# A change to a kernel

A Trainium2 kernel in Tile. Each change is traced through the code before it is run; then its result is given, and at the end why.

## The inputs

From the reference program:

~~~python
D_MODEL = 1024
BATCH = 1
SEQ = 512
DEPTH = 2
MIX_WIDTH = D_MODEL
N_GROUPS = 4
GROUP_WIDTH = MIX_WIDTH // N_GROUPS
EPS = 1e-6
ROPE_THETA = 10000.0
MLA_HEADS = 4
MLA_NOPE = 64
MLA_ROPE = 32
MLA_V = GROUP_WIDTH // MLA_HEADS
MLA_Q_LORA = 256
MLA_KV_LORA = 128
ATTN_BLOCK = 128
SG_HEADS = 4
SG_CHUNK = 128
SG_HALF = GROUP_WIDTH
HG_HEADS = 4
HG_KEY = 128
HG_VAL = GROUP_WIDTH // HG_HEADS
HG_CHUNK = 64
RET_HEADS = 4
RET_QK = 64
RET_V = GROUP_WIDTH // RET_HEADS
RET_CHUNK = 128
D_FF = 2816
PLE_DIM = 256
IN_SPLITS = (MLA_Q_LORA, MLA_KV_LORA, MLA_ROPE,
             SG_HALF, SG_HALF,
             HG_HEADS * HG_KEY, HG_HEADS * HG_KEY, HG_HEADS * HG_VAL, HG_HEADS * HG_VAL,
             RET_HEADS * RET_QK, RET_HEADS * RET_QK, RET_HEADS * RET_V, RET_HEADS * RET_V)
IN_WIDTH = sum(IN_SPLITS)
kernel_name = 'hybrid_parallel_mla_sgu_hgrn2_retention_macaron'
_first_inputs = setup_inputs
_narrow_inputs = setup_inputs
~~~

The reference program's inputs, by name, type and shape:

~~~text
x: float32 [1, 512, 1024]
p: float32 [2, 1, 512, 256]
positions: int32 [1, 512]
ffn1_norm: float32 [2, 1024]
ffn1_w_gate: float32 [2, 1024, 2816]
ffn1_w_up: float32 [2, 1024, 2816]
ffn1_w_down: float32 [2, 2816, 1024]
mix_norm: float32 [2, 1024]
w_in: float32 [2, 1024, 3488]
mla_q_norm: float32 [2, 256]
mla_w_uq: float32 [2, 256, 384]
mla_kv_norm: float32 [2, 128]
mla_w_ukv: float32 [2, 128, 512]
sg_ln: float32 [2, 256]
sg_w_s: float32 [2, 4, 128, 128]
sg_b_s: float32 [2, 4, 128]
hg_lb_logits: float32 [2, 512]
hg_norm: float32 [2, 256]
ret_norm: float32 [2, 256]
w_out: float32 [2, 1024, 1024]
ffn2_norm: float32 [2, 1024]
ffn2_w_gate: float32 [2, 1024, 2816]
ffn2_w_up: float32 [2, 1024, 2816]
ffn2_w_down: float32 [2, 2816, 1024]
ple_norm: float32 [2, 1024]
ple_w_proj: float32 [2, 256, 1024]
ple_w_gate: float32 [2, 1024, 1024]
final_norm: float32 [1024]
~~~

## The kernel

This version passes the check below.

~~~python
import math
from contextlib import ExitStack
import numpy as np
import concourse.bass as bass
import concourse.tile as tile
from concourse import mybir
from concourse._compat import with_exitstack
F32 = mybir.dt.float32
F32R = mybir.dt.float32r
BF16 = mybir.dt.bfloat16
I32 = mybir.dt.int32
U8 = mybir.dt.uint8
AF = mybir.ActivationFunctionType
ALU = mybir.AluOpType
AX = mybir.AxisListType
P = 128
D = 1024
T = 512
L = 2
FF = 2816
KD = D // P
NF = FF // P
NFH = NF // 2
NB = T // P
PLE = 256
EPS = 1e-6
HS = 4
HV = 64
RET_QK = 64
RET_CHUNK = 128
MLA_SCALE = (64 + 32) ** -0.5
MAGIC = 12582912.0
TWO_PI = 2.0 * math.pi
C1 = 6.28125
C2 = float(np.float32(math.floor((TWO_PI - C1) * 2**20) / 2**20))
C3 = float(np.float32(TWO_PI - C1 - C2))
PI_LO = float(np.nextafter(np.float32(math.pi), np.float32(0.0)))
V_MIX, V_FFN1, V_FFN2, V_PLE, V_FINAL = 1, 0, 2, 3, 8
C_MLA = 9 * KD
C_LB = C_MLA + 3 * L
C_HG = C_LB + 4 * L
C_RET = C_HG + 2 * L
NCOL = C_RET + 2 * L
PARTS = (8, 7, 7)
WB = 1024
K_ID, K_CAUS, K_D32, K_TOP = 7, 7 + P, 7 + 2 * P, 7 + 2 * P + 32
K_NEG, K_LEV = K_TOP, K_TOP + P
K_ALL = K_LEV + 5 * 32
@with_exitstack
def trunk(ctx, tc, xT, pT, pos, wgu, wdn, winT, winN, wout, wpg, wpp, wmla,
          sgw, sgb, vecs, rows, cst, dec, out):
    nc = tc.nc
    pe, act, dve, pool = nc.tensor, nc.scalar, nc.vector, nc.gpsimd
    cp = ctx.enter_context(tc.tile_pool(name="const", bufs=1))
    hp = ctx.enter_context(tc.tile_pool(name="resid", bufs=1))
    up = ctx.enter_context(tc.tile_pool(name="units", bufs=1))
    wp = ctx.enter_context(tc.tile_pool(name="weights", bufs=1))
    tp = ctx.enter_context(tc.tile_pool(name="temps", bufs=1))
    sp = ctx.enter_context(tc.tile_pool(name="small", bufs=1))
    pp = ctx.enter_context(tc.tile_pool(name="psum", bufs=1, space=bass.MemoryType.PSUM))
    uid = [0]
    def nm(s):
        uid[0] += 1
        return f"{s}{uid[0]}"
    def unit(dt=F32, shape=(P, 2, T), name="u"):
        return up.tile(list(shape), dt, tag="u", bufs=24, name=nm(name))
    def t2(shape=(P, T), dt=F32, name="t"):
        return tp.tile(list(shape), dt, tag="t", bufs=6, name=nm(name))
    def stile(name="st"):
        return tp.tile([P, 10, P], F32, tag="st", bufs=4, name=nm(name))
    def small(cols, name="s"):
        return sp.tile([P, cols], F32, tag="s", bufs=10, name=nm(name))
    def dense(name="d"):
        return pp.tile([P, T], F32, tag="d", bufs=4, name=nm(name))
    def mps(name="m"):
        return pp.tile([P, T], F32, tag="m", bufs=4, name=nm(name))
    urgent = lambda: tc.high_priority(offset=6000)
    h = [hp.tile([P, T], F32, name=f"h{k}") for k in range(KD)]
    vec = cp.tile([P, NCOL], F32, name="vec")
    cs = cp.tile([P, K_TOP], F32, name="cs")
    ident = cs[:, K_ID:K_ID + P]
    caus = cs[:, K_CAUS:K_CAUS + P]
    mk = cp.tile([P, 5, 32], U8, name="mk")
    onesr = cp.tile([P, P], F32R, name="onesr")
    pool.memset(onesr.bitcast(F32), 1.0)
    blk = cp.tile([P, P], F32, name="blk")
    pool.memset(blk, 0.0)
    for p0 in (0, HV):
        pool.memset(blk[p0:p0 + HV, p0:p0 + HV], 1.0 / HV)
    idb = cp.tile([P, P], BF16, name="idb")
    negb = cp.tile([P, P], BF16, name="negb")
    def gain(i, k):
        return vec[:, i * KD + k:i * KD + k + 1]
    def load(src, cols=WB):
        raw = wp.tile([P, WB], F32, tag="raw", bufs=2, name=nm("wr"))
        nc.sync.dma_start(out=raw[:, :cols], in_=src)
        return raw
    def parts(raw, cols=WB, keep=False):
        if keep:
            hi, lo = (unit(F32R, (P, WB), name="wk") for _ in range(2))
        else:
            hi = wp.tile([P, WB], F32R, tag="whi", bufs=3, name=nm("wh"))
            lo = wp.tile([P, WB], F32R, tag="wlo", bufs=3, name=nm("wl"))
        act.copy(hi[:, :cols], raw[:, :cols])
        dve.tensor_tensor(lo[:, :cols], raw[:, :cols], hi[:, :cols].bitcast(F32), op=ALU.subtract)
        return hi, lo
    def weights(src, cols=WB, keep=False):
        with urgent():
            return parts(load(src, cols), cols, keep)
    def mm3(o, a, b, start, stop):
        i = pe.matmul(o, lhsT=a[0], rhs=b[0], start=start, stop=False)
        pe.matmul(o, lhsT=a[0], rhs=b[1], start=False, stop=False)
        pe.matmul(o, lhsT=a[1], rhs=b[0], start=False, stop=stop)
        return i
    def after(i, earlier):
        tc.add_manual_dep(getattr(i, "ins", i), getattr(earlier, "ins", earlier).name,
                          mybir.DependencyInfo(mybir.DependencyClass.NoSync, mybir.DependencyReason.SCHED_ONLY),
                          reason="slots in turn")
    def inturn(i, earlier):
        if earlier is not None:
            after(i, earlier)
        return i
    def wpart(w, c0, n=P):
        return w[0][:, c0:c0 + n], w[1][:, c0:c0 + n]
    def xpart(x, c0=0, n=T):
        return x[:, 0, c0:c0 + n], x[:, 1, c0:c0 + n]
    def split(src, g=None, name="x"):
        x = unit(F32R, name=name)
        if g is None:
            act.copy(x[:, 0], src)
            dve.tensor_tensor(x[:, 1], src, x[:, 0].bitcast(F32), op=ALU.subtract)
        else:
            act.activation(x[:, 0], src, AF.Copy, scale=g)
            dve.scalar_tensor_tensor(x[:, 1], src, g, x[:, 0].bitcast(F32), op0=ALU.mult, op1=ALU.subtract)
        return x
    def rsqrt(src, n):
        v, r, t = small(n), small(n), small(n)
        dve.tensor_scalar(v, src, EPS, None, op0=ALU.add)
        return newton(v, r, t)
    def newton(v, r, t):
        dve.tensor_scalar(r.bitcast(I32), v.bitcast(I32), -0.5, 1597463007.0, op0=ALU.mult, op1=ALU.add)
        for _ in range(3):
            newton_step(v, r, t)
        return r
    def newton_step(v, r, t):
        dve.tensor_tensor(t, r, r, op=ALU.mult)
        dve.scalar_tensor_tensor(t, t, -0.5, v, op0=ALU.mult, op1=ALU.mult)
        dve.scalar_tensor_tensor(r, t, 1.5, r, op0=ALU.add, op1=ALU.mult)
    def row_rsqrt(acc, n, last=None, v=None):
        a = [t2(dt=F32R, name="ac") for _ in range(2)]
        act.copy(a[0], acc)
        dve.tensor_tensor(a[1], acc, a[0].bitcast(F32), op=ALU.subtract)
        q = mps("ms")
        for i in range(2):
            pe.matmul(q, lhsT=onesr, rhs=a[i], start=i == 0, stop=i == 1)
        return ln_rsqrt(q, n, tp.tile([P, T], F32, tag="r", bufs=3, name=nm("r")), last,
                        v is not None and (v, t2(name="rt")))
    def ln_rsqrt(q, n, r, last=None, vt=None):
        v, t = vt or (t2(name="rv"), t2(name="rt"))
        dve.tensor_scalar(v, q, 1.0 / n, EPS, op0=ALU.mult, op1=ALU.add)
        i = act.preload_act_table_set("natural_log_exp_and_others")
        if last is not None:
            after(i, last)
        after(act.activation(t, v, AF.Ln), i)
        after(act.activation(r, t, AF.Exp, scale=-0.5), i)
        newton_step(v, r, t)
        return r
    def columns(r, tag):
        q = mps("rc")
        for i in range(NB):
            pe.transpose(q[:, i * P:(i + 1) * P], r[:, i * P:(i + 1) * P], ident)
        c = sp.tile([P, NB], F32, tag=tag, bufs=1, name=nm(tag))
        dve.tensor_copy(c, q[:, 0:T:P])
        return c
    class Norm:
        def __init__(self, gi):
            self.gi = gi
            self.x = [None] * KD
            self.acc = None
        def add(self, k):
            self.x[k] = split(h[k], gain(self.gi, k))
            self.square(k)
        def square(self, k):
            if self.acc is None:
                self.acc = tp.tile([P, T], F32, tag="acc", bufs=1, name=nm("acc"))
                act.activation(self.acc, h[k], AF.Square)
            else:
                sq = t2(name="sq")
                self.last = act.activation(sq, h[k], AF.Square)
                dve.tensor_tensor(self.acc, self.acc, sq, op=ALU.add)
        def scale(self, cols=False):
            with urgent():
                if not cols:
                    self.r = row_rsqrt(self.acc, D, self.last)
                    return self.r
                self.vx = tp.tile([P, T], F32, tag="vx", bufs=1, name=nm("vx"))
                self.r = row_rsqrt(self.acc, D, self.last, v=self.vx)
                c = columns(self.r, "rc")
                c2 = sp.tile([P, NB], F32, tag="rc2", bufs=1, name=nm("rc2"))
                dve.tensor_tensor(c2, c, c, op=ALU.mult)
                self.rc = [c, c2]
            return self.r
    def ffn(idx, norm, done, first=None, nextw=None, hook=None):
        x = norm.x
        r = norm.scale()
        rh = tp.tile([P, T], F32, tag="r", bufs=3, name=nm("rh"))
        act.mul(rh, r, 0.5)
        f0 = 0
        for n in PARTS:
            hid = []
            for f in range(f0, f0 + n):
                ps = []
                for m in range(2):
                    if first:
                        ps.append(first.pop(0))
                        continue
                    w = nextw.pop(0) if nextw else weights(wgu[idx, f, m])
                    o = dense("gu")
                    for k in range(KD):
                        mm3(o, wpart(w, k * P), xpart(x[k]), k == 0, k == KD - 1)
                    ps.append(o)
                g = t2(name="g")
                dve.tensor_tensor(g, ps[0], r, op=ALU.mult)
                act.activation(g, g, AF.Silu)
                dve.tensor_tensor(g, g, ps[1], op=ALU.mult)
                hid.append(split(g, name="hid"))
                if f == 4 and hook is not None:
                    hook()
            for m in range(KD):
                w = weights(wdn[idx, m, :, f0 * P:(f0 + n) * P], n * P)
                o = dense("dn")
                for f in range(n):
                    mm3(o, wpart(w, f * P), xpart(hid[f]), f == 0, f == n - 1)
                t = t2(name="dn")
                dve.tensor_tensor(t, o, rh, op=ALU.mult)
                dve.tensor_tensor(h[m], h[m], t, op=ALU.add)
                if f0 + n == NF:
                    done(m)
            f0 += n
    tabs = {}
    def tables():
        pin = t2((P, T), I32, name="pin")
        posf = tp.tile([P, T], F32, tag="r", bufs=3, name="posf")
        nc.scalar.dma_start(out=pin, in_=pos)
        dve.tensor_copy(posf, pin)
        def sine(dst, inv, phase, turn):
            a, n = t2(name="ang"), t2(name="turn")
            dve.tensor_scalar(a, posf, inv, None, op0=ALU.mult)
            dve.tensor_scalar(n, a, 1.0 / TWO_PI, turn, op0=ALU.mult, op1=ALU.add)
            dve.tensor_scalar(n, n, MAGIC, None, op0=ALU.add)
            dve.tensor_scalar(n, n, MAGIC, None, op0=ALU.subtract)
            for c in (C1, C2, C3):
                dve.scalar_tensor_tensor(a, n, -c, a, op0=ALU.mult, op1=ALU.add)
            dve.tensor_scalar(a, a, phase, PI_LO, op0=ALU.add, op1=ALU.min)
            dve.tensor_scalar(a, a, -PI_LO, None, op0=ALU.max)
            act.activation(dst, a, AF.Sin)
        tm = cp.tile([P, T], F32, name="tabM")
        sine(tm, cs[:, 0:1], cs[:, 1:2], cs[:, 2:3])
        dve.tensor_scalar(tm, tm, cs[:, 3:4], None, op0=ALU.mult)
        pool.memset(tm[0:64], 1.0)
        tabs["m"] = tm
        co, si = t2(name="co"), t2(name="si")
        sine(co, cs[:, 4:5], cs[:, 5:6], cs[:, 6:7])
        sine(si, cs[:, 4:5], 0.0, 0.0)
        for j, s in enumerate("qk"):
            dt_ = t2(name="dec")
            nc.scalar.dma_start(out=dt_, in_=dec[j])
            for nme, src in (("c", co), ("s", si)):
                tb = cp.tile([P, T], F32, name=f"tab{nme}{s}")
                dve.tensor_tensor(tb, src, dt_, op=ALU.mult)
                tabs[nme + s] = tb
        ms = t2((P, K_ALL - K_TOP), name="masks")
        nc.scalar.dma_start(out=ms, in_=cst[:, K_TOP:K_ALL])
        dve.tensor_copy(mk.rearrange("p a b -> p (a b)"), ms[:, K_LEV - K_TOP:])
        act.copy(idb, ident)
        act.copy(negb, ms[:, 0:P])
    def values_out(st, diag, v, hh):
        o = mps("ov")
        for j in range(NB):
            c0 = j * P
            for e in range(2):
                vj = v(j)[:, (hh + e) * HV:(hh + e + 1) * HV]
                oe = o[e * HV:(e + 1) * HV]
                end = pe.matmul(oe[:, c0:c0 + P], lhsT=vj, rhs=diag(e, j), start=j == 0, stop=j == NB - 1)
            if j < NB - 1:
                b0 = (0, 3, 5)[j]
                for e in range(2):
                    vj = v(j)[:, (hh + e) * HV:(hh + e + 1) * HV]
                    oe = o[e * HV:(e + 1) * HV]
                    pe.matmul(oe[:, c0 + P:T], lhsT=vj, rhs=st[e][:, 4 + b0:4 + b0 + NB - 1 - j],
                              start=False, stop=False)
        return o, end
    def group_norm(os, vx, gates, gcol):
        y, v, t = unit(name="y"), unit(name="gv"), unit(name="gt")
        for c in range(2):
            act.copy(y[:, c], os[c])
            last = act.activation(t[:, c], os[c], AF.Square)
            q = mps("gq")
            pe.matmul(q, lhsT=blk, rhs=t[:, c], start=True, stop=True)
            dve.scalar_tensor_tensor(v[:, c], vx, EPS, q, op0=ALU.mult, op1=ALU.add)
        rr = unit(name="gr")
        i = act.preload_act_table_set("natural_log_exp_and_others")
        after(i, last)
        after(act.activation(t, v, AF.Ln), i)
        after(act.activation(rr, t, AF.Exp, scale=-0.5), i)
        newton_step(v, rr, t)
        res = []
        dve.tensor_tensor(y, y, gates, op=ALU.mult)
        for c in range(2):
            dve.scalar_tensor_tensor(y[:, c], y[:, c], vec[:, gcol + c:gcol + c + 1], rr[:, c], op0=ALU.mult, op1=ALU.mult)
            res.append(split(y[:, c], name="yT"))
        return res
    def mixers(l, norm, done):
        x = norm.x
        r = norm.scale(True)
        rc = norm.rc
        def tsteps(j):
            w = weights(winT[l, j])
            o = dense("z")
            for k in range(KD):
                i = mm3(o, wpart(w, k * P), xpart(x[k]), k == 0, k == KD - 1)
                if k % 4 == 3:
                    yield i
            return o
        def tchunk(j):
            g = tsteps(j)
            while True:
                try:
                    next(g)
                except StopIteration as e:
                    return e.value
        def scaled(dst, j):
            o = tchunk(j)
            with urgent():
                dve.tensor_tensor(dst, o, r, op=ALU.mult)
        def natural(j, evac):
            os = [dense("n") for _ in range(NB)]
            for b in range(4):
                w = weights(winN[l, 4 * j + b])
                for i in range(NB):
                    for e in range(2):
                        k = 2 * b + e
                        m = mm3(os[i], xpart(x[k], i * P, P), wpart(w, e * T, T), k == 0, k == KD - 1)
                    if i % 2:
                        yield m
            with urgent():
                for i in range(NB):
                    evac(i, os[i])
        def nat_tile(name):
            a = [unit(name=name) for _ in range(2)]
            return lambda i: a[i // 2][:, i % 2]
        lbv = vec[:, C_LB:]
        if l:
            m_, e0, e1 = small(4), small(4), small(4)
            l0, l1 = lbv[:, 0:4], lbv[:, 4:8]
            dve.tensor_tensor(m_, l0, l1, op=ALU.max)
            dve.tensor_tensor(e0, l0, m_, op=ALU.subtract)
            dve.tensor_tensor(e1, l1, m_, op=ALU.subtract)
            act.activation(e0, e0, AF.Exp)
            act.activation(e1, e1, AF.Exp)
            dve.tensor_tensor(m_, e0, e1, op=ALU.add)
            dve.reciprocal(m_, m_)
            lb = sp.tile([P, 4], F32, tag="lb", bufs=1, name="lb")
            dve.tensor_tensor(e0, e0, m_, op=ALU.mult)
            dve.tensor_tensor(e1, e1, m_, op=ALU.mult)
            dve.tensor_tensor(lb, e0, e1, op=ALU.add)
            dve.tensor_tensor(lb, lb, e0, op=ALU.subtract)
            lbm1 = sp.tile([P, 4], F32, tag="lbm1", bufs=1, name="lbm1")
            dve.tensor_scalar(lbm1, lb, -1.0, None, op0=ALU.add)
        def hgrn_gates(b):
            q, kk, ff = unit(name="q"), unit(name="k"), unit(name="f")
            for e in range(2):
                hh = 2 * b + e
                k_, f_ = kk[:, e], ff[:, e]
                scaled(k_, 4 * b + e)
                act.activation(f_, k_, AF.Relu, scale=-1.0)
                i = act.activation(k_, k_, AF.Relu)
                ea, eb, s_ = t2(name="ea"), t2(name="eb"), t2(name="es")
                if e == 0:
                    t = act.preload_act_table_set("natural_log_exp_and_others")
                    after(t, i)
                    i = t
                after(act.activation(ea, f_, AF.Exp, scale=-1.0), i)
                after(act.activation(eb, k_, AF.Exp, scale=-1.0), i)
                dve.tensor_tensor(s_, ea, eb, op=ALU.add)
                act.activation(f_, s_, AF.Ln)
                act.activation(f_, f_, AF.Exp, scale=-1.0)
                dve.tensor_tensor(s_, s_, f_, op=ALU.mult)
                dve.scalar_tensor_tensor(s_, s_, 2.0, f_, op0=ALU.subtract, op1=ALU.mult)
                if l:
                    dve.scalar_tensor_tensor(ea, eb, lb[:, hh:hh + 1], ea, op0=ALU.mult, op1=ALU.add)
                    dve.scalar_tensor_tensor(k_, eb, lbm1[:, hh:hh + 1], s_, op0=ALU.mult, op1=ALU.mult)
                else:
                    dve.scalar_tensor_tensor(k_, eb, -1.0, s_, op0=ALU.mult, op1=ALU.mult)
                dve.scalar_tensor_tensor(f_, ea, -1.0, s_, op0=ALU.mult, op1=ALU.mult)
                o = tchunk(4 * b + 2 + e)
                with urgent():
                    act.copy(q[:, e], o)
            return q, kk, ff
        class Hgrn:
            def __init__(self, b, q, kk, ff, wait):
                self.b, self.q, self.k = b, q, kk
                self.st = stile("hst")[:, 0:8].rearrange("p (e j) t -> p e (j t)", e=2)
                pool.memset(self.st, 0.0)
                self.sc = tp.tile([P, 8, 32], F32, tag="sc", bufs=2, name=nm("sc"))
                dve.tensor_tensor(self.sc, self.near(wait),
                                  cs[:, K_D32:K_D32 + 32].unsqueeze(1).to_broadcast([P, 8, 32]), op=ALU.mult)
                dve.tensor_tensor(q, q, ff, op=ALU.mult)
                self.d = ff.rearrange("p e t -> p (e t)")
                self.d2 = stile("hd").rearrange("p a t -> p (a t)")
                self.at = 0
            def near(self, wait):
                o = mps("nr")
                for e in range(2):
                    for j in range(NB):
                        for g in range(4):
                            s_ = slice(j * P + 32 * g, j * P + 32 * g + 32)
                            n = (e * NB + j) * 32
                            inturn(pe.matmul(o[32 * g:32 * g + 32, n:n + 32], lhsT=self.k[:, e, s_],
                                             rhs=self.q[:, e, s_], start=True, stop=True), wait)
                            wait = None
                return o[:, 0:256].rearrange("p (n t) -> p n t", n=8)
            def stv(self, e):
                return self.st[:, e].rearrange("p (j t) -> p j t", j=NB)
            def level(self, lev, wait):
                w = 1 << lev
                q, k, st = self.q, self.k, self.st
                if lev < 5:
                    dve.copy_predicated(self.sc, mk[:, lev].unsqueeze(1).to_broadcast([P, 8, 32]), self.near(wait))
                elif lev == 5:
                    o = mps("lv")
                    for e in range(2):
                        for j in range(NB):
                            for g in range(2):
                                a0, n = j * P + 64 * g, (e * NB + j) * 32
                                inturn(pe.matmul(o[64 * g:64 * g + 32, n:n + 32], lhsT=k[:, e, a0:a0 + 32],
                                                 rhs=q[:, e, a0 + 32:a0 + 64], start=True, stop=True), wait)
                                wait = None
                    for e in range(2):
                        for g in range(2):
                            act.copy(self.stv(e)[64 * g:64 * g + 32, :, 64 * g + 32:64 * g + 64],
                                     o[64 * g:64 * g + 32, e * P:(e + 1) * P].rearrange("p (j t) -> p j t", j=NB))
                else:
                    o = mps("lv")
                    for e in range(2):
                        for j in range(NB):
                            a0, n = j * P, (e * NB + j) * 64
                            inturn(pe.matmul(o[0:64, n:n + 64], lhsT=k[:, e, a0:a0 + 64],
                                             rhs=q[:, e, a0 + 64:a0 + P], start=True, stop=True), wait)
                            wait = None
                    for e in range(2):
                        act.copy(self.stv(e)[0:64, :, 64:P],
                                 o[0:64, e * 256:(e + 1) * 256].rearrange("p (j t) -> p j t", j=NB))
                n = T // w
                d = self.d.rearrange("p (n s) -> p n s", s=2)
                def view(z, side):
                    return z.rearrange("p e (n s w) -> p (e n) s w", s=2, w=w)[:, :, side, :]
                dve.tensor_tensor(view(q, 1), view(q, 1), d[:, :, 0:1].to_broadcast([P, n, w]), op=ALU.mult)
                dve.tensor_tensor(view(k, 0), view(k, 0), d[:, :, 1:2].to_broadcast([P, n, w]), op=ALU.mult)
                nxt = self.d2[:, self.at:self.at + n]
                dve.tensor_tensor(nxt.unsqueeze(2), d[:, :, 0:1], d[:, :, 1:2], op=ALU.mult)
                self.d, self.at = nxt, self.at + n
            def out(self, v):
                b, q, k = self.b, self.q, self.k
                for e in range(2):
                    for g in range(4):
                        p0 = 32 * g
                        act.copy(self.stv(e)[p0:p0 + 32, :, p0:p0 + 32], self.sc[p0:p0 + 32, e * NB:(e + 1) * NB])
                kt = unit(name="kt")
                for e in range(2):
                    o = mps("kt")
                    for j in range(NB - 1):
                        pe.transpose(o[:, j * P:(j + 1) * P], k[:, e, j * P:(j + 1) * P], ident)
                    act.copy(kt[:, e, 0:384], o[:, 0:384])
                kv = mps("kv")[:, 0:384].rearrange("p (e j d) -> p e j d", e=2, j=3)
                for e in range(2):
                    for j in range(NB - 1):
                        pe.matmul(kv[:, e, j], lhsT=kt[:, e, j * P:(j + 1) * P],
                                  rhs=v(j)[:, (2 * b + e) * HV:(2 * b + e + 1) * HV], start=True, stop=True)
                s = t2((P, 2, 3, HV), name="hs")
                dve.tensor_copy(s[:, :, 0], kv[:, :, 0])
                for j in range(1, NB - 1):
                    for e in range(2):
                        dve.scalar_tensor_tensor(s[:, e, j], s[:, e, j - 1], self.d[:, e * NB + j:e * NB + j + 1],
                                                 kv[:, e, j], op0=ALU.mult, op1=ALU.add)
                o = mps("ov")
                for j in range(NB):
                    c = slice(j * P, (j + 1) * P)
                    for e in range(2):
                        hh = 2 * b + e
                        end = pe.matmul(o[e * HV:(e + 1) * HV, c], lhsT=v(j)[:, hh * HV:(hh + 1) * HV],
                                        rhs=self.st[:, e, c], start=j == 0, stop=False)
                for j in range(1, NB):
                    c = slice(j * P, (j + 1) * P)
                    for e in range(2):
                        end = pe.matmul(o[e * HV:(e + 1) * HV, c], lhsT=s[:, e, j - 1], rhs=q[:, e, c],
                                        start=False, stop=j == NB - 1)
                return o, end
        def ret_rot(j, s):
            tb = [tabs["c" + s], tabs["s" + s]]
            oa = yield from tsteps(12 + 2 * j)
            ob = yield from tsteps(13 + 2 * j)
            u = unit(name="rot")
            with urgent():
                t = t2(name="ro")
                dve.tensor_tensor(u[:, 0], oa, tb[0], op=ALU.mult)
                dve.tensor_tensor(t, ob, tb[1], op=ALU.mult)
                dve.tensor_tensor(u[:, 0], u[:, 0], t, op=ALU.subtract)
                t = t2(name="ro")
                dve.tensor_tensor(u[:, 1], oa, tb[1], op=ALU.mult)
                dve.tensor_tensor(t, ob, tb[0], op=ALU.mult)
                dve.tensor_tensor(u[:, 1], u[:, 1], t, op=ALU.add)
            hd = unit(name="rh")
            for hh in range(HS):
                for e in range(2):
                    p0 = 64 * (hh % 2) + 32 * e
                    nc.gpsimd.dma_start(out=hd[p0:p0 + 32, hh // 2], in_=u[32 * hh:32 * hh + 32, e])
            rot.append(hd)
        def ret_scores(kq, kk):
            st = stile("rst")
            o = mps("rd").rearrange("p (j t) -> p j t", j=NB)
            for j in range(NB):
                s_ = slice(j * P, (j + 1) * P)
                pe.matmul(o[:, j], lhsT=kk[:, s_], rhs=kq[:, s_], start=True, stop=True)
            dve.tensor_tensor(st[:, 0:4], o, caus.unsqueeze(1).to_broadcast([P, NB, P]), op=ALU.mult)
            o = mps("ro")
            pe.matmul(o[:, 0:384], lhsT=kk[:, 0:P], rhs=kq[:, P:T], start=True, stop=True)
            act.copy(st[:, 4:7], o[:, 0:384].rearrange("p (j t) -> p j t", j=3))
            o = mps("ro")
            pe.matmul(o[:, 0:256], lhsT=kk[:, P:2 * P], rhs=kq[:, 256:T], start=True, stop=True)
            pe.matmul(o[:, 256:384], lhsT=kk[:, 256:384], rhs=kq[:, 384:T], start=True, stop=True)
            act.copy(st[:, 7:10], o[:, 0:384].rearrange("p (j t) -> p j t", j=3))
            return st
        hg = [hgrn_gates(b) for b in range(2)]
        g0 = C_MLA + l * 3
        lat, rot = {}, []
        def latents():
            cqx = []
            acc = tp.tile([P, T], F32, tag="acc", bufs=1, name=nm("acc"))
            for e in range(2):
                o = yield from tsteps(10 + e)
                with urgent():
                    cqx.append(split(o, vec[:, g0 + e:g0 + e + 1]))
                    if e == 0:
                        act.activation(acc, o, AF.Square)
                    else:
                        sq = t2(name="sq")
                        act.activation(sq, o, AF.Square)
                        dve.tensor_tensor(acc, acc, sq, op=ALU.add)
            o = yield from tsteps(8)
            with urgent():
                ckx = split(o, vec[:, g0 + 2:g0 + 3])
                sq = t2(name="sq")
                act.activation(sq, o, AF.Square)
                v, t, rr = unit(name="lv"), unit(name="lt"), unit(name="lr")
                for e, (a, n) in enumerate(((acc, 256), (sq, P))):
                    q = mps("ms")
                    pe.matmul(q, lhsT=onesr.bitcast(F32), rhs=a, start=True, stop=True)
                    dve.tensor_scalar(t[:, e], q, 1.0 / n, None, op0=ALU.mult)
                    dve.scalar_tensor_tensor(v[:, e], norm.vx, EPS, t[:, e], op0=ALU.mult, op1=ALU.add)
                act.activation(t, v, AF.Ln)
                act.activation(rr, t, AF.Exp, scale=-0.5)
                newton_step(v, rr, t)
                rkv = rr[:, 1]
                tabq = t[:, 0]
                dve.scalar_tensor_tensor(tabq, rr[:, 0], MLA_SCALE, tabs["m"], op0=ALU.mult, op1=ALU.mult)
                rkvc = columns(rkv, "rkvc")
            op_ = yield from tsteps(9)
            with urgent():
                tr = t2(name="tr")
                dve.tensor_tensor(tr[64:P], tabs["m"][64:P], r[64:P], op=ALU.mult)
                ta, tb = t2(name="ka"), t2(name="kb")
                dve.tensor_tensor(ta[64:96], op_[64:96], tr[64:96], op=ALU.mult)
                dve.tensor_tensor(tb[64:96], op_[96:128], tr[96:128], op=ALU.mult)
                krot = t2(name="krot")
                dve.tensor_tensor(krot[64:96], ta[64:96], tb[64:96], op=ALU.add)
                dve.tensor_tensor(krot[96:128], ta[64:96], tb[64:96], op=ALU.add)
            lat.update(cq=cqx, ck=ckx, rkv=rkv, tabq=tabq, rkvc=rkvc, krot=krot)
        V = nat_tile("v")
        def ev_v(i, o):
            act.activation(V(i)[:, 0:256], o[:, 0:256], AF.Copy, scale=rc[0][:, i:i + 1])
            act.activation(V(i)[:, 256:512], o[:, 256:512], AF.Copy, scale=rc[1][:, i:i + 1])
        def values():
            yield from natural(0, ev_v)
            for i in range(NB):
                vr = V(i)[:, 256:512].rearrange("p (g d) -> p g d", d=HV)
                mu = small(HS)
                dve.tensor_reduce(out=mu, in_=vr, axis=AX.X, op=ALU.add)
                dve.tensor_scalar(mu, mu, 1.0 / HV, None, op0=ALU.mult)
                dve.tensor_tensor(vr, vr, mu.unsqueeze(2).to_broadcast([P, HS, HV]), op=ALU.subtract)
        def dense_steps():
            yield from latents()
            yield from values()
            yield from ret_rot(0, "q")
            yield from ret_rot(1, "k")
        hgs, todo = [], []
        for lev in range(7):
            todo += [(lev, 0), (lev, 1)]
        for n, i in enumerate(dense_steps()):
            if n < 2:
                continue
            if n == 2:
                hgs = [Hgrn(b, *hg[b], i) for b in range(2)]
            while todo and (14 - len(todo)) * 1.4 + 2 <= n:
                lev, b = todo.pop(0)
                hgs[b].level(lev, i)
        oc = []
        for g in hgs:
            o, hg_end = g.out(V)
            oc.append(o)
        rq_, rk_ = rot
        cqx, ckx, rkv, tabq, rkvc, krot = (lat[n] for n in ("cq", "ck", "rkv", "tabq", "rkvc", "krot"))
        wq = weights(wmla[l, :, 0:1024])
        wkv = weights(wmla[l, :, 1024:1536], 512)
        qh, kh = [], []
        for b in range(2):
            qt, kt = unit(name="qh"), unit(name="kh")
            for e in range(2):
                hh = 2 * b + e
                o = dense("uq")
                for k in range(2):
                    mm3(o, wpart(wq, (k * HS + hh) * P), xpart(cqx[k]), k == 0, k == 1)
                with urgent():
                    dve.tensor_tensor(qt[:, e], o, tabq, op=ALU.mult)
            o = dense("uk")
            mm3(o, wpart(wkv, b * P), xpart(ckx), True, True)
            with urgent():
                for e in range(2):
                    p0 = 64 * e
                    dve.tensor_tensor(kt[0:64, e], o[p0:p0 + 64], rkv[p0:p0 + 64], op=ALU.mult)
                act.copy(kt[64:P], krot[64:P].unsqueeze(1).to_broadcast([64, 2, T]))
            qh += [qt[:, 0], qt[:, 1]]
            kh += [kt[:, 0], kt[:, 1]]
        va = unit(shape=(P, NB, 256), name="va")
        for i in range(NB):
            o = dense("uv")
            mm3(o[:, 0:256], xpart(ckx, i * P, P), wpart(wkv, 256, 256), True, True)
            with urgent():
                act.activation(va[:, i], o[:, 0:256], AF.Copy, scale=rkvc[:, i:i + 1])
        yTa = []
        for b in range(2):
            pts = []
            for e in range(2):
                hh = 2 * b + e
                pr, ls = stile("pr"), small(NB, "ls")
                rl = small(NB, "rl")
                for i in range(NB):
                    n = (i + 1) * P
                    a0 = i * (i + 1) // 2
                    o = mps("sc")
                    pe.matmul(o[:, :n], lhsT=qh[hh][:, i * P:n], rhs=kh[hh][:, 0:n], start=True, stop=False)
                    pe.matmul(o[:, i * P:n], lhsT=idb, rhs=negb, start=False, stop=True)
                    mx = small(1, "mx")
                    dve.tensor_reduce(out=mx, in_=o[:, :n], axis=AX.X, op=ALU.max, negate=True)
                    pi = pr[:, a0:a0 + i + 1].rearrange("p j t -> p (j t)")
                    exp_end = act.activation(pi, o[:, :n], AF.Exp, bias=mx, accum_out=ls[:, i:i + 1])
                    dve.reciprocal(rl[:, i:i + 1], ls[:, i:i + 1])
                    dve.tensor_scalar(pi, pi, rl[:, i:i + 1], None, op0=ALU.mult)
                pt = stile("pt")
                for j in range(NB):
                    b0 = (0, 4, 7, 9)[j]
                    o = mps("pt")
                    for i in range(j, NB):
                        a0 = i * (i + 1) // 2
                        pe.transpose(o[:, (i - j) * P:(i - j + 1) * P], pr[:, a0 + j], ident)
                    act.copy(pt[:, b0:b0 + NB - j], o[:, :(NB - j) * P].rearrange("p (j t) -> p j t", t=P))
                pts.append(pt)
            o = mps("oa")
            for j in range(NB):
                b0 = (0, 4, 7, 9)[j]
                for e in range(2):
                    hh = 2 * b + e
                    mla_end = pe.matmul(o[e * HV:(e + 1) * HV, j * P:T], lhsT=va[:, j, hh * HV:(hh + 1) * HV],
                              rhs=pts[e][:, b0:b0 + NB - j], start=j == 0, stop=j == NB - 1)
            yTa.append(split(o, name="yT"))
        G = {}
        for m in (1, 0):
            G[m] = unit(name="g")
            for e in range(2):
                scaled(G[m][:, e], 16 + 2 * m + e)
                after(act.activation(G[m][:, e], G[m][:, e], AF.Silu), exp_end)
        od = []
        for b in range(2):
            st = [ret_scores(rq_[64 * e:64 * e + 64, b], rk_[64 * e:64 * e + 64, b]) for e in range(2)]
            od.append(values_out(st, lambda e, j, st=st: st[e][:, j], V, 4 + 2 * b)[0])
        yTd = group_norm(od, norm.vx, G[1], C_RET + 2 * l)
        UV = nat_tile("uv")
        def ev_uv(i, o):
            act.activation(UV(i), o, AF.Gelu, scale=rc[0][:, i:i + 1])
        for _ in natural(1, ev_uv):
            pass
        rw = t2((P, 256), name="rows")
        nc.scalar.dma_start(out=rw, in_=rows[l])
        ws = tp.tile([P, HS, P], F32, tag="ws", bufs=1, name=nm("ws"))
        after(nc.scalar.dma_start(out=ws, in_=sgw[l]), mla_end)
        bs = sp.tile([P, HS], F32, tag="bs", bufs=1, name=nm("bs"))
        nc.scalar.dma_start(out=bs, in_=sgb[l])
        dve.tensor_tensor(ws, ws, caus.unsqueeze(1).to_broadcast([P, HS, P]), op=ALU.mult)
        vn = unit(shape=(P, NB, 256), name="vn")
        mv = small(8)
        for i in range(NB):
            st6 = small(6)
            dve.bn_stats(out=st6, in_=UV(i)[:, 256:512])
            dve.bn_aggr(out=mv[:, 2 * i:2 * i + 2], in_=st6)
        rs = rsqrt(mv[:, 1:8:2], NB)
        for i in range(NB):
            dve.tensor_scalar(vn[:, i], UV(i)[:, 256:512], mv[:, 2 * i:2 * i + 1], rs[:, i:i + 1],
                              op0=ALU.subtract, op1=ALU.mult)
        dve.tensor_tensor(vn, vn, rw.unsqueeze(1).to_broadcast([P, NB, 256]), op=ALU.mult)
        yb = unit(shape=(P, NB, 256), name="yb")
        for g in range(2):
            o = mps("sg").rearrange("p (e i d) -> p e i d", e=2, i=NB)
            for e in range(2):
                hh = 2 * g + e
                pe.matmul(o[:, e], lhsT=ws[:, hh], rhs=vn[:, :, hh * HV:(hh + 1) * HV], start=True, stop=True)
            for e in range(2):
                hh = 2 * g + e
                for i in range(NB):
                    dve.scalar_tensor_tensor(yb[:, i, hh * HV:(hh + 1) * HV], o[:, e, i], bs[:, hh:hh + 1],
                                             UV(i)[:, hh * HV:(hh + 1) * HV], op0=ALU.add, op1=ALU.mult)
        yTb = []
        for c in range(2):
            o = mps("yT")
            for i in range(NB):
                pe.transpose(o[:, i * P:(i + 1) * P], yb[:, i, c * P:(c + 1) * P], ident)
            yTb.append(split(o, name="yT"))
        yTc = group_norm(oc, norm.vx, G[0], C_HG + 2 * l)
        yT = yTa + yTb + yTc + yTd
        for m in range(KD):
            w = weights(wout[l, m])
            o = dense("y")
            order = (0, 1, 2, 3, 6, 7, 4, 5)
            for n, k in enumerate(order):
                mm3(o, wpart(w, k * P), xpart(yT[k]), n == 0, n == KD - 1)
            dve.tensor_tensor(h[m], h[m], o, op=ALU.add)
            done(m)
    def ple(l, norm, done):
        x = norm.x
        px = []
        with urgent():
            for k in range(2):
                pr = t2(name="p")
                nc.sync.dma_start(out=pr, in_=pT[l, :, k, :])
                px.append(split(pr, name="px"))
        r = norm.scale()
        def chunk(m, w, wpj, c0=0, n=T):
            c = slice(c0, c0 + n)
            oj, o = dense("pp"), dense("pg")
            for s in (1, 0) if m == 0 else (0, 1):
                if s == 0:
                    for k in range(2):
                        mm3(oj[:, :n], wpart(wpj, (m % 4 * 2 + k) * P), xpart(px[k], c0, n), k == 0, k == 1)
                else:
                    for k in range(KD):
                        mm3(o[:, :n], wpart(w, k * P), xpart(x[k], c0, n), k == 0, k == KD - 1)
            g = t2((P, n), name="pg")
            i = dve.tensor_tensor(g, o[:, :n], r[:, c], op=ALU.mult)
            act.activation(g, g, AF.Sigmoid)
            dve.tensor_tensor(g, g, oj[:, :n], op=ALU.mult)
            dve.tensor_tensor(h[m][:, c], h[m][:, c], g, op=ALU.add)
            return i
        if done is not None:
            for m in range(KD):
                if m % 4 == 0:
                    wpj = weights(wpp[l, :, m // 4 * WB:(m // 4 + 1) * WB])
                chunk(m, weights(wpg[l, m]), wpj)
                done(m)
            return
        wpj = weights(wpp[l, :, 0:WB])
        acc = tp.tile([P, T], F32, tag="acc", bufs=1, name="accf")
        for m in range(KD // 2):
            chunk(m, weights(wpg[l, m]), wpj)
            if m == 0:
                act.activation(acc, h[m], AF.Square)
            else:
                sq = t2(name="sq")
                act.activation(sq, h[m], AF.Square)
                dve.tensor_tensor(acc, acc, sq, op=ALU.add)
        wpj = weights(wpp[l, :, WB:2 * WB], keep=True)
        ws = [weights(wpg[l, m], keep=True) for m in range(KD // 2, KD)]
        n = T // 2
        tail = []
        f = onesr.bitcast(F32)
        def mean(c, sq):
            q = mps("ms")[:, :n]
            pe.matmul(q, lhsT=f, rhs=acc[:, c], start=True, stop=False)
            pe.matmul(q, lhsT=f, rhs=sq, start=False, stop=True)
            tail.append((c, q))
        for c0 in (0, n):
            c = slice(c0, c0 + n)
            for m in range(KD // 2, KD):
                last = chunk(m, ws[m - KD // 2], wpj, c0, n)
                if c0 and m == KD // 2:
                    mean(*half)
                sq = t2((P, n), name="sq")
                i = act.activation(sq, h[m][:, c], AF.Square)
                if m < KD - 1:
                    dve.tensor_tensor(acc[:, c], acc[:, c], sq, op=ALU.add)
            half = c, sq
        mean(*half)
        for c, q in tail:
            rows_ = unit(shape=(P, 4, n), name="rf")
            s, v, t = (rows_[:, e] for e in range(3))
            if c.start:
                ln_rsqrt(q, D, s, i, (v, t))
            else:
                dve.tensor_scalar(v, q, 1.0 / D, EPS, op0=ALU.mult, op1=ALU.add)
                newton(v, s, t)
            for k in range(0, KD, 2):
                o = unit(shape=(P, 2, n), name="fin")
                for e in range(2):
                    i_ = dve.scalar_tensor_tensor(o[:, e], h[k + e][:, c], gain(V_FINAL, k + e), s, op0=ALU.mult, op1=ALU.mult)
                    if k >= KD // 2:
                        after(i_, last)
                (nc.sync, nc.scalar)[k // 2 % 2].dma_start(out=out[:, k:k + 2, c], in_=o)
    norm = Norm(V_FFN1)
    nc.scalar.dma_start(out=vec, in_=vecs)
    warm = small(1)
    act.copy(warm, onesr[:, 0:1].bitcast(F32))
    o = dense("warm")
    wide = onesr.bitcast(BF16)
    for _ in range(20):
        pe.matmul(o[:, 0:2 * P], lhsT=wide[:, 0:P], rhs=wide, start=True, stop=True)
    raw, hi, lo = [], [], []
    for m in range(2):
        raw.append(wp.tile([P, WB], F32, tag="raw", bufs=2, name=f"wr0{m}"))
        hi.append(wp.tile([P, WB], F32R, tag="whi", bufs=3, name=f"wh0{m}"))
        lo.append(wp.tile([P, WB], F32R, tag="wlo", bufs=3, name=f"wl0{m}"))
    first = [dense("gu") for _ in range(2)]
    prev = None
    for k in range(KD):
        prev = inturn(nc.sync.dma_start(out=h[k], in_=xT[:, k, :]), prev)
        norm.x[k] = split(h[k], gain(V_FFN1, k))
        for m in range(2):
            if k % 2 == 0:
                c = slice(k * P, (k + 2) * P)
                prev = inturn(nc.sync.dma_start(out=raw[m][:, c], in_=wgu[0, 0, m, :, c]), prev)
                act.copy(hi[m][:, c], raw[m][:, c])
                dve.tensor_tensor(lo[m][:, c], raw[m][:, c], hi[m][:, c].bitcast(F32), op=ALU.subtract)
            mm3(first[m], wpart((hi[m], lo[m]), k * P), xpart(norm.x[k]), k == 0, k == KD - 1)
    nextw = []
    with urgent():
        for m in range(2):
            w = unit(shape=(P, WB), name="wr")
            hi = wp.tile([P, WB], F32R, tag="whi", bufs=3, name=f"wh1{m}")
            lo = wp.tile([P, WB], F32R, tag="wlo", bufs=3, name=f"wl1{m}")
            for k in range(0, KD, 4):
                c = slice(k * P, (k + 4) * P)
                prev = inturn(nc.sync.dma_start(out=w[:, c], in_=wgu[0, 1, m, :, c]), prev)
                i = act.copy(hi[:, c], w[:, c])
                dve.tensor_tensor(lo[:, c], w[:, c], hi[:, c].bitcast(F32), op=ALU.subtract)
                if m == 0:
                    split_end = i
            nextw.append((hi, lo))
    for k in range(KD):
        norm.square(k)
        if k == 5:
            after(norm.last, split_end)
    inturn(nc.sync.dma_start(out=cs, in_=cst[:, 0:K_TOP]), prev)
    for l in range(L):
        nxt = Norm(4 * l + V_MIX)
        ffn(2 * l, norm, nxt.add, first, nextw, tables if l == 0 else None)
        norm, nxt = nxt, Norm(4 * l + V_FFN2)
        mixers(l, norm, nxt.add)
        norm, nxt = nxt, Norm(4 * l + V_PLE)
        ffn(2 * l + 1, norm, nxt.add)
        last = l == L - 1
        if last:
            ple(l, nxt, None)
        else:
            norm, nxt = nxt, Norm(4 * (l + 1) + V_FFN1)
            ple(l, norm, nxt.add)
            norm = nxt
def _shape_constants():
    f = np.float32
    cst = np.zeros((P, K_ALL), f)
    inv16 = (10000.0 ** (-np.arange(0, 32, 2, dtype=f) / f(32))).astype(f)
    inv32 = (10000.0 ** (-np.arange(0, 64, 2, dtype=f) / f(64))).astype(f)
    p = np.arange(P)
    cst[64:, 0] = inv16[p[64:] % 16]
    cst[64:96, 1] = math.pi / 2
    cst[64:96, 2] = 0.25
    cst[:, 3] = 1.0
    cst[96:112, 3] = -1.0
    cst[:, 4] = inv32[p % 32]
    cst[:, 5] = math.pi / 2
    cst[:, 6] = 0.25
    cst[:, K_ID:K_ID + P] = np.eye(P)
    cst[:, K_CAUS:K_CAUS + P] = p[None, :] >= p[:, None]
    cst[:, K_NEG:K_NEG + P] = np.where(p[None, :] <= p[:, None], 0.0, -1e30)
    s, t = p[:, None] % 32, np.arange(32)[None, :]
    cst[:, K_D32:K_D32 + 32] = s == t
    for lev in range(5):
        w = 1 << lev
        cst[:, K_LEV + 32 * lev:K_LEV + 32 * lev + 32] = (s // (2 * w) == t // (2 * w)) & (s % (2 * w) < w) & (t % (2 * w) >= w)
    gam = np.log1p(-np.exp2(-(5.0 + np.arange(HS))))[p // 32]
    t = np.arange(T) - T // 2
    dec = np.stack([np.exp(gam[:, None] * t), np.exp(-gam[:, None] * t) * RET_QK**-0.5]).astype(f)
    return cst, dec
def _layout(i):
    a = {k: np.asarray(v) for k, v in i.items()}
    con = np.ascontiguousarray
    r = {}
    r["xT"] = con(a["x"][0].T.reshape(KD, P, T).transpose(1, 0, 2))
    r["pT"] = con(a["p"][:, 0].transpose(0, 2, 1).reshape(L, 2, P, T).transpose(0, 2, 1, 3))
    r["pos"] = con(np.broadcast_to(a["positions"][0][None], (P, T)))
    def cols(w, n):
        return w.reshape(L, -1, P, n, P).transpose(0, 3, 2, 1, 4).reshape(L, n, P, -1)
    g = [np.stack([cols(a[f"ffn{n}_w_gate"], NF), cols(a[f"ffn{n}_w_up"], NF)], axis=2) for n in (1, 2)]
    r["wgu"] = con(np.stack(g, axis=1).reshape(2 * L, NF, 2, P, WB))
    r["wdn"] = con(np.stack([cols(a["ffn1_w_down"], KD), cols(a["ffn2_w_down"], KD)], axis=1).reshape(2 * L, KD, P, NF * P))
    w = a["w_in"]
    o = np.cumsum([0, 256, 128, 32, 256, 256, 512, 512, 256, 256, 256, 256, 256, 256])
    CQ, CKV, KPE, ZU, ZV, HQ, HF, HI, HG, RQ, RK, RV, RG = o[:-1]
    n = np.arange
    pe = KPE + n(32)
    sw = KPE + (n(32) + 16) % 32
    half = lambda b, e: (b + 64 * n(HS)[:, None] + 32 * e + n(32)[None, :]).ravel()
    hd = lambda b, j: b + j * P + n(P)
    ch = []
    for b in range(2):
        ch += [hd(HF, 2 * b), hd(HF, 2 * b + 1), hd(HQ, 2 * b), hd(HQ, 2 * b + 1)]
    ch += [hd(CKV, 0), np.concatenate([pe, sw, pe, sw]), hd(CQ, 0), hd(CQ, 1),
           half(RQ, 0), half(RQ, 1), half(RK, 0), half(RK, 1), hd(HG, 0), hd(HG, 1), hd(RG, 0), hd(RG, 1)]
    r["winT"] = con(cols(w[:, :, np.concatenate(ch)], len(ch)))
    nat = np.concatenate([n(256) + c for c in (HI, RV, ZU, ZV)])
    wn = w[:, :, nat].reshape(L, 4, 2, P, 2, T)
    r["winN"] = con(wn.transpose(0, 4, 1, 3, 2, 5).reshape(L, 8, P, WB))
    r["wout"], r["wpg"] = con(cols(a["w_out"], KD)), con(cols(a["ple_w_gate"], KD))
    r["wpp"] = con(a["ple_w_proj"].reshape(L, 2, P, KD, P).transpose(0, 2, 3, 1, 4).reshape(L, P, 2048))
    qc = np.concatenate([96 * hh + np.concatenate([n(96), 64 + (n(32) + 16) % 32]) for hh in range(HS)])
    uq = a["mla_w_uq"][:, :, qc].reshape(L, 2, P, HS * P).transpose(0, 2, 1, 3).reshape(L, P, 1024)
    kv = a["mla_w_ukv"].reshape(L, P, HS, 2, 64).transpose(0, 1, 3, 2, 4).reshape(L, P, 512)
    r["wmla"] = con(np.concatenate([uq, kv], axis=2))
    r["sgw"] = con(a["sg_w_s"].transpose(0, 3, 1, 2))
    r["sgb"] = con(a["sg_b_s"].transpose(0, 2, 1))
    col = lambda v: v.reshape(-1, P).T
    vs = []
    for l in range(L):
        vs += [col(a[k][l]) for k in ("ffn1_norm", "mix_norm", "ffn2_norm", "ple_norm")]
    vs.append(col(a["final_norm"]))
    for l in range(L):
        vs += [col(a["mla_q_norm"][l]), col(a["mla_kv_norm"][l])]
    for k in ("hg_lb_logits", "hg_norm", "ret_norm"):
        vs += [col(a[k][l]) for l in range(L)]
    r["vecs"] = con(np.concatenate(vs, axis=1))
    r["rows"] = con(np.broadcast_to(a["sg_ln"][:, None], (L, P, 256)))
    r["cst"], r["dec"] = _shape_constants()
    return r
_ORDER = ["xT", "pT", "pos", "wgu", "wdn", "winT", "winN", "wout", "wpg", "wpp", "wmla",
          "sgw", "sgb", "vecs", "rows", "cst", "dec"]
def kernel(**inputs):
    import concourse.bacc as _bacc
    from concourse.bass_utils import run_bass_kernel_spmd as _run
    nc = _bacc.Bacc("TRN2", target_bir_lowering=False, num_devices=1)
    laid = _layout(inputs)
    arrays, args = {}, []
    for name in _ORDER:
        a = laid[name]
        arrays[f"in_{name}"] = a
        args.append(nc.dram_tensor(f"in_{name}", a.shape, mybir.dt.from_np(a.dtype), kind="ExternalInput").ap())
    args.append(nc.dram_tensor("out_h", (P, KD, T), F32, kind="ExternalOutput").ap())
    with tile.TileContext(nc) as tc:
        trunk(tc, *args)
    r = _run(nc, [arrays], core_ids=[0])
    got = r.results[0]["out_h"]
    return np.ascontiguousarray(got.transpose(1, 0, 2).reshape(D, T).T)[None]
~~~

## The check

Each version is built for the chip and then run in the instruction-level simulator with its race detector on. The run must end, and the outputs must be finite and agree with the reference within bounds. A version can fail by a data race, a semaphore race, a deadlock, NaN or inf, wrong values, a read of memory that it has not written, or a refusal by the build. The simulator fills memory that was never written with NaN and refuses most reads of bytes that still belong to an earlier tile. Tile gives a tile its slot at its first write; tiles of one tag take their slots in the order in which the code first writes them, while other ready work may be reordered; a deadlock over slots is found when the kernel is built.

## Change 1, to the kernel above

~~~diff
--- before.py
+++ after.py
@@ -673,22 +673,18 @@
                     mla_end = pe.matmul(o[e * HV:(e + 1) * HV, j * P:T], lhsT=va[:, j, hh * HV:(hh + 1) * HV],
                               rhs=pts[e][:, b0:b0 + NB - j], start=j == 0, stop=j == NB - 1)
             yTa.append(split(o, name="yT"))
-        G = {}
-        for m in (1, 0):
-            G[m] = unit(name="g")
-            for e in range(2):
-                scaled(G[m][:, e], 16 + 2 * m + e)
-                after(act.activation(G[m][:, e], G[m][:, e], AF.Silu), exp_end)
+        UV = nat_tile("uv")
+        def ev_uv(i, o):
+            act.activation(UV(i), o, AF.Copy, scale=rc[0][:, i:i + 1])
+        for _ in natural(1, ev_uv):
+            pass
+        for i in range(NB):
+            gelu_end = act.activation(UV(i), UV(i), AF.Gelu)
+            after(gelu_end, exp_end)
         od = []
         for b in range(2):
             st = [ret_scores(rq_[64 * e:64 * e + 64, b], rk_[64 * e:64 * e + 64, b]) for e in range(2)]
             od.append(values_out(st, lambda e, j, st=st: st[e][:, j], V, 4 + 2 * b)[0])
-        yTd = group_norm(od, norm.vx, G[1], C_RET + 2 * l)
-        UV = nat_tile("uv")
-        def ev_uv(i, o):
-            act.activation(UV(i), o, AF.Gelu, scale=rc[0][:, i:i + 1])
-        for _ in natural(1, ev_uv):
-            pass
         rw = t2((P, 256), name="rows")
         nc.scalar.dma_start(out=rw, in_=rows[l])
         ws = tp.tile([P, HS, P], F32, tag="ws", bufs=1, name=nm("ws"))
@@ -724,6 +720,13 @@
             for i in range(NB):
                 pe.transpose(o[:, i * P:(i + 1) * P], yb[:, i, c * P:(c + 1) * P], ident)
             yTb.append(split(o, name="yT"))
+        G = {}
+        for m in (1, 0):
+            G[m] = unit(name="g")
+            for e in range(2):
+                scaled(G[m][:, e], 16 + 2 * m + e)
+                after(act.activation(G[m][:, e], G[m][:, e], AF.Silu), gelu_end)
+        yTd = group_norm(od, norm.vx, G[1], C_RET + 2 * l)
         yTc = group_norm(oc, norm.vx, G[0], C_HG + 2 * l)
         yT = yTa + yTb + yTc + yTd
         for m in range(KD):
~~~

### Trace

1. The diff, hunk by hunk.
   - Hunk 1a removes the `G` loop (tag "u" tiles, "d" banks through `scaled`) from before the retention part.
   - Hunk 1b moves `UV = nat_tile("uv")` and `natural(1, ev_uv)` ahead of `od`. Evacuation is now `AF.Copy` with scale, then an in-place `AF.Gelu` per `i`, with `gelu_end` ordered after `exp_end`.
   - Hunk 1c removes `yTd = group_norm(od, ...)` from directly behind the `od` loop.
   - Hunk 2 puts the `G` loop, ordered after `gelu_end`, and `yTd` after the `yTb` loop, just before `yTc`. Tags touched: "u" (24), "d" (4), "m" (4), "t" (6).

2. Names and operands of the new evacuation. `UV(i)` is `a[i // 2][:, i % 2]`, [128, 512] F32; `o` is a whole "d" bank, [128, 512]. `AF.Copy` with a [P, 1] scale is already the form of `ev_v`. Gelu(scale·x) equals Gelu of the scaled copy. `natural(1, ...)` is run to its end by `for _ in`, so all four `UV(i)` are written before the Gelu reads them. `UV(i)` goes through `AF.Gelu` in place with identical input and output ranges. This closes.

3. `gelu_end` is bound at i = 3 before the `G` loop reads it. `after(..., gelu_end)` runs from an earlier ScalarE instruction to a later one, and `exp_end` comes from the MLA loop further up. No backward edge arises from these.

4. "d" banks: `natural` takes four `dense("n")`, each released by its `ev_uv` copy. The later `scaled` calls take one at a time, released by the multiply into `G[m]`. This closes.

5. "m" banks, bufs=4. Who holds them at the `od` loop? `o, hg_end = g.out(V)` with `oc.append(o)` returns two `mps("ov")`. Their only readers are in `group_norm(oc, ...)`: `act.copy(y[:, c], os[c])` and the Square. So oc[0] and oc[1] hold 2 of 4 through the MLA part, which rotates in the other two.

6. The `od` loop by hand.
   - b = 0: `ret_scores` rotates "rd", "ro", "ro" through 2 free banks, each released by its copy to `st`. Then `values_out` takes one for od[0], so 3 are held.
   - b = 1: "rd", "ro", "ro" go through the single remaining bank in turn, and od[1] takes it.
   - Held now: oc[0], oc[1], od[0], od[1] = 4 of 4.

7. Next "m" request before the change: inside `group_norm(od)` with c = 0, `act.copy(y[:, c], os[c])` and Square come first, and only then `q = mps("gq")`. od[0] has had both readers, so its bank serves "gq". That order closes in the old code.

8. Next "m" request after the change: `o = mps("sg")` at g = 0. Its first write is `pe.matmul(o[:, e], lhsT=ws[:, hh], rhs=vn[...])`. It needs a fifth bank while four are held. The last readers of oc and od stand only in the two `group_norm` calls, now both behind this loop in the code.

9. Could the scheduler pull the od readers ahead, since reordering of ready work is allowed? The first reader is `act.copy(y[:, c], os[c])` with `y = unit(name="y")`, tag "u". Tiles of one tag are first written in code order. Between stand `yb = unit(...)`, the two `yTb` splits and `G[1]`, `G[0]`, all tag "u". `yb` is first written by `dve.scalar_tensor_tensor(yb[...], o[:, e, i], ...)`, which reads the "sg" bank. So y cannot get a slot before yb, and yb cannot be written before "sg" has a bank.

10. The cycle: "sg" waits for an "m" bank; the bank waits for the copy and Square of od[0]; that copy writes y; y waits in tag "u" for yb; yb reads "sg". The oc banks are no way out, as their readers write a y later still. Priorities do not break it, since none of these edges is timing. It occurs already in layer l = 0.

11. Remaining places, "u" slots: at `yb` the live units are x 8, yTa 2, UV 2, vn 1 and yb 1, below 24. At `group_norm(od)`: yTa 2, UV or yTb 2, G 2, plus y, v, t, rr and two splits, also below 24. No further fault comes from "u" capacity. Table sets: Gelu then Silu, and `preload_act_table_set` stays behind the Square inside `group_norm`. No wrong function follows.

12. Weighing: arithmetic, names and operand rules of the moved code hold. The bank count does not: four "m" banks are pinned by oc and od when "sg" asks for a fifth, and the "u" order seals the loop on every schedule. The forecast is a deadlock over slots, found when the kernel is built.

Verdict before the run: it deadlocks (chance of passing: 3 in 100).

### Result

The version deadlocked.

~~~text
DeadlockException: Deadlock detected!
Tile bs1890_12326 (needed by I-12327, InstDMACopy from kernel.py::693) is waiting for a slot of tag 'bs' of pool 'small' (bufs=1); all of that tag's slots are held by bs683_4607.
Tile sg694_4644 (needed by I-4645, InstMatmult from kernel.py::711) is waiting for a slot of tag 'm' of pool 'psum' (bufs=4); all of that tag's slots are held by ov549_3998, ov555_4045, ov671_4545, ov680_4588.
Tile y737_4880 (needed by I-4881, InstMatmult from kernel.py::111) is waiting for a slot of tag 'd' of pool 'psum' (bufs=4); all of that tag's slots are held by z704_4689, z708_4722, z713_4756, z717_4789.
Tile wh753_4989 (needed by I-4991, InstTensorCopy from kernel.py::104) is waiting for a slot of tag 'whi' of pool 'weights' (bufs=3); all of that tag's slots are held by wh735_4876, wh741_4913, wh747_4951.
Tile wr764_5063 (needed by I-5064, InstDMACopy from kernel.py::96) is waiting for a slot of tag 'raw' of pool 'weights' (bufs=2); all of that tag's slots are held by wr752_4987, wr758_5025.
If the tiles on a line above must be live at the same time, raise bufs= for their tag or give some of them another tag.
  line 966, in kernel: with tile.TileContext(nc) as tc:
~~~

## Trying a fix

Steps 6 to 10 found it: sg694 lacks an "m" bank because ov549 and ov555 (oc) and ov671 and ov680 (od) hold all four. The gates z704 to z717 queue behind yb. Gates and yTd must precede "sg", yet stay behind the Gelu.

~~~diff
--- before.py
+++ after.py
@@ -686,4 +686,11 @@
             st = [ret_scores(rq_[64 * e:64 * e + 64, b], rk_[64 * e:64 * e + 64, b]) for e in range(2)]
             od.append(values_out(st, lambda e, j, st=st: st[e][:, j], V, 4 + 2 * b)[0])
+        G = {}
+        for m in (1, 0):
+            G[m] = unit(name="g")
+            for e in range(2):
+                scaled(G[m][:, e], 16 + 2 * m + e)
+                after(act.activation(G[m][:, e], G[m][:, e], AF.Silu), gelu_end)
+        yTd = group_norm(od, norm.vx, G[1], C_RET + 2 * l)
         rw = t2((P, 256), name="rows")
         nc.scalar.dma_start(out=rw, in_=rows[l])
@@ -721,11 +728,4 @@
                 pe.transpose(o[:, i * P:(i + 1) * P], yb[:, i, c * P:(c + 1) * P], ident)
             yTb.append(split(o, name="yT"))
-        G = {}
-        for m in (1, 0):
-            G[m] = unit(name="g")
-            for e in range(2):
-                scaled(G[m][:, e], 16 + 2 * m + e)
-                after(act.activation(G[m][:, e], G[m][:, e], AF.Silu), gelu_end)
-        yTd = group_norm(od, norm.vx, G[1], C_RET + 2 * l)
         yTc = group_norm(oc, norm.vx, G[0], C_HG + 2 * l)
         yT = yTa + yTb + yTc + yTd
~~~

The copy and Square of od[0] free a bank for "gq", and after yTd only oc holds banks, so "sg" finds two free. The gates use "d" and "u" alone and no longer wait for yb. Tag "u" peaks at 24 even when x 8, V 2, rotations 2, yTa 2, UV 2 and G 2 are all counted with the six of group_norm. The remaining risk is a hidden ordering edge between the Gelu and Silu, though all such edges point forward. Chance of passing: 90 in 100.

The patched version passed the check.

The run confirms that moving the gates and `yTd` ahead of "sg" cures the slot fault; the patched version was not run on a chip. It gives up their late place behind `yTb`, keeping Gelu before Silu. The cause's "must precede" is too strong for the gates: normalising `od` first and gating later would also free its banks. The forecast's "'d' and 'u' alone" is false: `weights` also takes "raw", "whi" and "wlo".

## Why change 1 failed

The deciding rule, stated with the check, is that tiles of one tag are first written in the order of the code. It kept the readers of `od` from running early. Before the change, `group_norm(od, ...)` stood ahead of the `mps("sg")` loop and freed two banks there, so the loop could run although `oc` stayed held.

On a chip. The build stops while the instructions are being ordered, so no program exists and nothing reaches a chip.

The trace in hindsight. The forecast of a deadlock was right. Step 9 decided it, with the counts of steps 6 and 8.

Step 4 is false where it says the `scaled` calls "take one at a time": the message shows four `z` tiles holding every "d" bank. Their release is a multiply into `G[m]`, whose first write stands behind that of `yb`. This is a consequence of the "sg" wait, not a second cause, and in the patched version the gates stand ahead of `yb`.

Step 9's list of tag "u" tiles omits `vn`. It is first written before the "sg" matmul, so it blocks nothing.

Step 1's list of tags is wrong at its edges. No moved line takes a "t" tile, and the list omits "raw", "whi" and "wlo", which `natural` and `scaled` take through `weights`. Step 6 calls every release a copy to `st`, but the "rd" bank is released by the multiply with `caus`. Neither slip alters the bank count.

To carry over. When a change moves the last readers of a held tile later in the code, count the slots of its tag at every request in between. If they run out, check whether those readers can still run early, or whether a tile that they write or need must queue in its tag behind something that needs such a slot.
